# A change to a kernel

A Trainium2 kernel in Tile for eight cores. Each change is traced through the code before it is run; then its result is given, and at the end why.

## The inputs

From the reference program:

~~~python
D_MODEL = 1024
BATCH = 1
SEQ = 512
DEPTH = 2
D_MIX = D_MODEL
SB_HEAD_DIM = 64
SB_HEADS = (D_MIX // 2) // SB_HEAD_DIM
SB_WIDTH = SB_HEADS * SB_HEAD_DIM
SB_BLOCK = 128
GLA_HEADS = 4
GLA_DV = (D_MIX // 2) // GLA_HEADS
GLA_DK = GLA_DV // 2
GLA_K_WIDTH = GLA_HEADS * GLA_DK
GLA_V_WIDTH = GLA_HEADS * GLA_DV
GLA_RANK = 16
GLA_GATE_NORM = 16.0
GLA_CHUNK = 64
D_IN_PROJ = 3 * SB_WIDTH + 2 * GLA_K_WIDTH + 2 * GLA_V_WIDTH + GLA_RANK
N_GROUPS = 4
EXPERTS_PER_GROUP = 8
TOP_K_IN_GROUP = 2
D_EXPERT = 256
N_MOD = 6
EPS = 1e-6
kernel_name = "hybrid_sb_gla_hmoe_adaln"
_drawn_inputs = setup_float32
def setup_float32(seed: int = 0) -> dict:
    key = jax.random.key(0)
    ks = jax.random.split(key, 20)
    f32 = jnp.float32
    nrm = lambda k, shape, s: jax.random.normal(k, shape, f32) * s
    L, D = DEPTH, D_MODEL
    return {
        "x": nrm(ks[0], (BATCH, SEQ, D), 1.0),
        "c": nrm(ks[1], (BATCH, D), 1.0),
        "w_ada": nrm(ks[2], (L, D, N_MOD * D), 0.5 * D ** -0.5),
        "b_ada": nrm(ks[3], (L, N_MOD * D), 0.02),
        "norm_mix": 1.0 + nrm(ks[4], (L, D), 0.02),
        "norm_ffn": 1.0 + nrm(ks[5], (L, D), 0.02),
        "w_in": nrm(ks[6], (L, D, D_IN_PROJ), D ** -0.5),
        "w_gk2": nrm(ks[7], (L, GLA_RANK, GLA_K_WIDTH), GLA_RANK ** -0.5),
        "b_gk": 2.0 + nrm(ks[8], (L, GLA_K_WIDTH), 0.1),
        "q_gain": 1.0 + nrm(ks[9], (L, SB_HEAD_DIM), 0.02),
        "k_gain": 1.0 + nrm(ks[10], (L, SB_HEAD_DIM), 0.02),
        "gla_gain": 1.0 + nrm(ks[11], (L, GLA_DV), 0.02),
        "w_out": nrm(ks[12], (L, D_MIX, D), D_MIX ** -0.5),
        "w_router_grp": nrm(ks[13], (L, D, N_GROUPS), D ** -0.5),
        "b_router_grp": nrm(ks[14], (L, N_GROUPS), 0.01),
        "w_router_exp": nrm(ks[15], (L, D, N_GROUPS * EXPERTS_PER_GROUP), D ** -0.5),
        "b_router_exp": nrm(ks[16], (L, N_GROUPS * EXPERTS_PER_GROUP), 0.01),
        "w_gate": nrm(ks[17], (L, N_GROUPS, EXPERTS_PER_GROUP, D, D_EXPERT), D ** -0.5),
        "w_up": nrm(ks[18], (L, N_GROUPS, EXPERTS_PER_GROUP, D, D_EXPERT), D ** -0.5),
        "w_down": nrm(ks[19], (L, N_GROUPS, EXPERTS_PER_GROUP, D_EXPERT, D), D_EXPERT ** -0.5),
    }
def setup_float32(seed=0):
    import zlib
    import numpy as np
    out = dict(_drawn_inputs(seed))
    spreads = {}
    factors = {'norm_mix': 4.057,
     'norm_ffn': 3.149,
     'b_gk': 3.142,
     'q_gain': 8.0,
     'k_gain': 7.466,
     'gla_gain': 7.547,
     'b_router_grp': 5.635,
     'b_router_exp': 4.292}
    for name, (base, spread) in spreads.items():
        noise = np.random.default_rng([zlib.crc32(name.encode()), seed]).standard_normal(out[name].shape)
        drawn = base * np.exp(spread * noise) if base else spread * noise
        out[name] = __import__('jax').numpy.asarray(drawn.astype(out[name].dtype))
    for name, factor in factors.items():
        out[name] = (out[name] * factor).astype(out[name].dtype)
    return out
def setup_inputs():
    return {k: jnp.asarray(v).astype(jnp.bfloat16) for k, v in setup_float32(0).items()}
~~~

## The kernel

This version passes the check below. Parts that the changes do not touch are left out, as marked.

~~~python
import numpy as np
from concourse import mybir, bass
from concourse.kernels.custom_comms.mesh import (
    tile_mesh_allgather_device,
    tile_mesh_alltoall_device,
)
F32 = mybir.dt.float32
F16 = mybir.dt.float16
BF = mybir.dt.bfloat16
I32 = mybir.dt.int32
ACT = mybir.ActivationFunctionType
OP = mybir.AluOpType
AX = mybir.AxisListType
# ... lines 14 to 17 left out
CAP = 64
# ... lines 19 to 27 left out
def _tables():
    i = np.arange(128)
    a, b = i[:, None], i[None, :]
    same = (a // 64) == (b // 64)
    parts = {
        "ident": (a == b) * 1.0,
# ... lines 34 to 44 left out
        "iota": np.broadcast_to(np.arange(64)[None, :] - BIG, (128, 64)),
# ... lines 46 to 51 left out
def kernel(tc, ins, outs):
    nc = tc.nc
    ve, te, gp, sy = nc.vector, nc.tensor, nc.gpsimd, nc.sync
    tab_np, off = _tables()
    table = nc.inline_tensor(tab_np, name="tables16")
    with tc.sbuf_pool(name="sb", bufs=1) as pool, tc.sbuf_pool(name="wk", bufs=1) as wk, tc.psum_pool(
        name="ps", bufs=8
    ) as pp, tc.manual_schedule(
        engines={mybir.EngineType.PE, mybir.EngineType.Activation, mybir.EngineType.DVE}
    ):
        def ps(dt=F32):
            n = 512 if dt == F32 else 1024
            return pp.tile([128, n], dt, name="ps", tag="ps")
        def after(later, earlier, sync=True):
            cls = mybir.DependencyClass.Sync if sync else mybir.DependencyClass.NoSync
            tc.add_manual_dep(
                later.ins, earlier.ins.name, mybir.DependencyInfo(cls, mybir.DependencyReason.DATA), reason="gate"
            )
        sc = nc.scalar
        act_set = sc.preload_act_table_set
        def warm(n, dep=None):
            p = ps()
            for i in range(n):
                m = te.matmul(p[:], wz[:, 0:128], wz[:], start=True, stop=True)
                if i == 0 and dep is not None:
                    after(m, dep)
        def exchange(pairs):
            with tc.collective(
                replica_groups=GROUPS, shared_outs=[o for o, _, _ in pairs], sems=len(pairs)
            ) as cc:
                inc = [
                    cc.remote_dma_broadcast_einops(o, i, remote_sem=cc.sems[n], **kw)
                    for n, (o, i, kw) in enumerate(pairs)
                ]
                for n, (o, i, kw) in enumerate(pairs):
# ... lines 87 to 94 left out
        cb = pool.tile([128, 1], BF, name="cb")
        sy.dma_start(out=cb[:], in_=ins["c"][0].rearrange("(p o) -> p o", o=1))
        wa = [pool.tile([128, 6144], BF, name=f"wa{l}", tag=f"tW{l}") for l in range(2)]
# ... lines 98 to 100 left out
        T = {k: tab[:, o : o + n] for k, (o, n) in off.items()}
        xb = pool.tile([128, 4, 1024], BF, name="xb", tag="tC")
# ... lines 103 to 105 left out
        vecs = pool.tile([128, 128], BF, name="vecs")
# ... lines 107 to 115 left out
        wo = [None, None]
        wgu = [None, None]
        wd = [None, None]
        gqk = [pool.tile([128, 2, 64], BF, name=f"gqk{l}") for l in range(2)]
        small = [pool.tile([128, 68], BF, name=f"small{l}") for l in range(2)]
        wrf = [pool.tile([128, 8, 36], BF, name=f"wrf{l}") for l in range(2)]
        brr = [pool.tile([1, 36], BF, name=f"brr{l}") for l in range(2)]
        def load_win(l):
            wi[l] = pool.tile([128, 8, 528], BF, name=f"wi{l}", tag="wi")
# ... lines 125 to 143 left out
        def load_small(l):
            s = small[l]
            hh = pid // 2
            gp.memset(s[0:64, 0:64], 0.0)
            sy.dma_start(out=s[0:16, 0:64], in_=ins["w_gk2"][l][:, bass.ds(hh * 64, 64)])
            sy.dma_start(out=s[16:17, 0:64], in_=ins["b_gk"][l : l + 1, bass.ds(hh * 64, 64)])
            sy.dma_start(out=gqk[l][:, 0], in_=ins["q_gain"][l : l + 1, :].to_broadcast([128, 64]))
            sy.dma_start(out=gqk[l][:, 1], in_=ins["k_gain"][l : l + 1, :].to_broadcast([128, 64]))
# ... lines 152 to 163 left out
        def load_wout(l):
            wo[l] = pool.tile([128, 8, 128], BF, name=f"wo{l}", tag="wo")
            for h in range(2):
                sy.dma_start(
                    out=wo[l][h * 64 : h * 64 + 64],
                    in_=ins["w_out"][l][h * 512 : h * 512 + 512, :].rearrange("(r p) c -> p r c", p=64),
                )
        def load_exp(l, gate=None):
            wgu[l] = pool.tile([128, 4, 8, 512], BF, name=f"wgu{l}", tag="wgu")
            wd[l] = pool.tile([128, 4, 2, 1024], BF, name=f"wd{l}", tag="wd")
            for e in range(4):
                for o, nm in ((0, "w_gate"), (256, "w_up")):
# ... lines 176 to 179 left out
                    if gate is not None:
                        after(d, gate)
                d = sy.dma_start(out=wd[l][:, e], in_=ins["w_down"][l, 0, e].rearrange("(k p) f -> p k f", p=128))
                if gate is not None:
                    after(d, gate)
# ... lines 185 to 188 left out
        gp.tensor_copy(idf[:], T["ident"])
        idb = pool.tile([128, 128], BF, name="idb")
        gp.tensor_copy(idb[:], T["ident"])
        tricf = pool.tile([128, 258], F32, name="tricf")
        gp.tensor_copy(tricf[:, 0:128], T["tric"])
        gp.tensor_copy(tricf[:, 128:256], T["suffc"])
        gp.tensor_copy(tricf[:, 256:258], T["chunk"])
        onesf = pool.tile([128, 128], F32, name="onesf")
        gp.memset(onesf[:], 1.0)
        ones16 = pool.tile([128, 128], F16, name="ones16")
        gp.memset(ones16[:], 1.0)
        def rsqrt(out, in_, n, tmp):
            ve.tensor_scalar(tmp, in_, 1.0 / n, EPS, op0=OP.mult, op1=OP.add)
# ... lines 202 to 206 left out
        ve.tensor_scalar(csg[:, 0:1], csg[:, 0:1], 1.0, None, op0=OP.add)
# ... lines 208 to 214 left out
        def gemv(name, jobs, dsts):
            n = len(jobs)
            p = ps()
            for i, (l, j) in enumerate(jobs):
# ... lines 219 to 223 left out
            def send():
                ve.tensor_reduce(
                    mp[:], p[:, 0 : 2 * n].rearrange("p (n t) -> p n t", t=2), axis=AX.X, op=OP.add
                )
                tile_mesh_allgather_device(tc, mg[:], mp[:], "R p f -> S p R f", replica_groups=GROUPS)
            def finish():
                ms = pool.tile([128, n], F32, name=f"ms{name}")
                got = ve.tensor_reduce(ms[:], mg[:].rearrange("p r f -> p f r"), axis=AX.X, op=OP.add)
                o = 0
                for l, j0, j1 in dsts:
                    w = j1 - j0
                    ve.tensor_tensor(mods[:, l, j0:j1], ms[:, o : o + w], vT2[:, l, j0:j1], op=OP.add)
                    o += w
                return got
# ... lines 238 to 240 left out
        pvv = ps(BF)
        te.transpose(pvv[:, 0:128], vecs[:], idb[:])
        ve.tensor_copy(vT[:], pvv[:, 0:128])
        xTb = pool.tile([128, 8, 512], BF, name="xTb", tag="wd")
# ... lines 245 to 248 left out
        for t in range(4):
            p = ps(BF)
# ... lines 251 to 253 left out
        for ts in ((0, 1), (2, 3)):
            for t in ts:
                if t < 2:
                    sqj = wk.tile([128, 1024], BF, name="sqj", tag="f2k", bufs=2)
                    sc.activation(sqj[:], xb[:, t], ACT.Square, accum_out=ss0[:, t : t + 1])
            for t in ts:
                (ve.tensor_copy if t % 2 == 0 else sc.copy)(
                    xTb[:, :, t * 128 : (t + 1) * 128], pxs[t][:].rearrange("p (k n) -> p k n", k=8)
                )
        warm(10)
# ... lines 264 to 266 left out
        def fullgain(dst, l, sc_chunk, nrm):
            ve.scalar_tensor_tensor(
# ... lines 269 to 272 left out
                op0=OP.add,
# ... lines 274 to 276 left out
        after(sy.dma_start(out=wa[0][:, 2048:6144], in_=ins["w_ada"][0][:, 2048:6144]), gotA)
# ... lines 278 to 295 left out
        def shift_copy(sr):
            srt = wk.tile([2, 528], F32, name="sr")
            (ve.tensor_copy if not srn else sc.copy)(srt[:, 0:512], sr[0][0:2, :])
            (ve.tensor_copy if not srn else sc.copy)(srt[:, 512:528], sr[1][0:2, 0:16])
            sr0s.append(srt)
            srn.append(1)
        def shift_bcast():
            sr = sr0s.pop()
            pb_, pc = ps(), ps()
            te.matmul(pb_[:], onesf[0:2, :], sr[:, 0:512], start=True, stop=True)
            te.matmul(pc[:, 0:16], onesf[0:2, :], sr[:, 512:528], start=True, stop=True)
            sc.copy(shw[:, 0:512], pb_[:])
            sc.copy(shw[:, 512:528], pc[:, 0:16])
        sk = pool.tile([128, 8], F32, name="sk")
        sqk = pool.tile([128, 64], F32, name="sqk")
        qk32 = pool.tile([128, 2, 4, 64], F32, name="qk32")
        gate = pool.tile([128, 2, 256], F32, name="gate")
        ggb = []
        ly = [0]
# ... lines 315 to 322 stand in the diff
        lr2 = pool.tile([128, 4, 64], F16, name="lr2")
        gp.memset(lr2[:], 0.0)
        gp.memset(lr2[:, :, 16:17], 1.0)
        def evac1(t, pb, plr, rs):
            ve.scalar_tensor_tensor(
                p1[:, t, 0:512], pb[t][:], rs[:, t : t + 1], shw[:, 0:512], op0=OP.mult, op1=OP.add
            )
            if t < 3:
                evac2(t)
            for h in range(2):
                sc.activation(
                    sqk[:],
# ... lines 335 to 338 left out
        def evac2(t):
            ve.tensor_tensor(qk32[:, 1, t], p1[:, t, 64:128], ggb[ly[0]][:], op=OP.mult)
            ve.tensor_scalar(gate[:, 1, t * 64 : t * 64 + 64], p1[:, t, 192:256], -30.0, None, op0=OP.max)
        def evac_lr(plr, rs):
            for t in range(4):
                ve.scalar_tensor_tensor(
                    lrf[:, t],
                    plr[:, t * 16 : t * 16 + 16],
                    rs[:, t : t + 1],
                    shw[:, 512:528],
                    op0=OP.mult,
                    op1=OP.add,
# ... lines 351 to 361 left out
        xT = pool.tile([128, 512], F32, name="xT")
        ve.tensor_copy(xT[:].unsqueeze(1), xTb[:, bass.ds(pv, 1), :])
        for t in (2, 3):
            sqj = wk.tile([128, 1024], BF, name="sqj", tag="f2k", bufs=2)
# ... lines 366 to 369 left out
        def proj0(k, t):
            for i, h in enumerate((hhi, hlo)):
# ... lines 372 to 393 left out
        warm(8)
        finB = [None]
        own = pool.tile([128, 2, 6], F32, name="own")
        ownG = pool.tile([128, 2, 2], F32, name="ownG")
        cst = pool.tile([128, 2, 36], F32, name="cst")
        wrof = pool.tile([128, 2, 36], BF, name="wrof")
        idb1 = pool.tile([128, 1], BF, name="idb1")
        gp.memset(idb1[:], 1.0)
        sf2 = pool.tile([128, 2, 8, 2], F16, name="sf2")
        def router_const(l):
            p = ps()
            for k in range(8):
                for i in range(2):
                    te.matmul(
                        p[:, 0:36],
                        sf2[:, l, k, i : i + 1].to_broadcast([128, 128]),
# ... lines 410 to 414 left out
            sc.copy(cst[:, l], p[:, 0:36])
# ... lines 416 to 422 left out
        def mods_finish():
            finB[0]()
            fullgain(Gm, 1, 1, 48)
            for l in range(2):
                fullgain(Gf, l, 4, 56)
            for l in range(2):
                ve.tensor_copy(
                    own[:, l, :].unsqueeze(2),
                    mods[:, l].rearrange("p (c d) -> p c d", c=6)[:, :, bass.ds(pv, 1)],
                )
                ve.tensor_copy(ownG[:, l, 0:1], Gm[:, l, bass.ds(pv, 1)])
                ve.tensor_copy(ownG[:, l, 1:2], Gf[:, l, bass.ds(pv, 1)])
            for l in range(2):
                ve.tensor_copy(wrof[:, l], wrf[l][:, bass.ds(pv, 1), :].rearrange("p a b -> p (a b)"))
                ve.tensor_copy(sf2[:, l, :, 0], mods[:, l, 24:32])
# ... lines 438 to 445 stand in the diff
                with tc.For_i(1, 512 // CAP, 1):
                    ve.tensor_scalar(iot[:], iot[:], float(CAP), None, op0=OP.add)
                    with tc.For_i(0, 4, 1) as e:
                        oh = wk.tile([128, 4, CAP], F16, name="ohx", tag="az", bufs=3)
                        ve.tensor_tensor(
                            oh[:],
                            iot[:].unsqueeze(1).to_broadcast([128, 4, CAP]),
                            posm[:]
                            .rearrange("p (t e) -> p t e", t=4)[:, :, bass.ds(e, 1)]
                            .to_broadcast([128, 4, CAP]),
                            op=OP.is_equal,
                        )
                        pw = wk.tile([128, 4, CAP], F16, name="pwx", tag="az", bufs=3)
                        ve.tensor_tensor(
                            pw[:], oh[:], cmb[:, :, bass.ds(e, 1)].to_broadcast([128, 4, CAP]), op=OP.mult
                        )
# ... lines 462 to 468 stand in the diff
                                te.matmul(
                                    p[0:64, :],
                                    oh[:, t],
                                    rT[:, 4 * n : 4 * n + 4, t * 128 : (t + 1) * 128],
                                    start=t == 0,
                                    stop=t == 3,
                                )
                            sc.copy(xs[:, n * 512 : (n + 1) * 512], p[0:64, :])
                        p = ps(F16)
                        for k in range(8):
                            te.transpose(
                                p[:, k * 64 : (k + 1) * 64], xs[:, k * 128 : (k + 1) * 128], T["ident"][0:64, 0:64]
                            )
                        xg = wk.tile([128, 8, CAP], F16, name="xgx", tag="az", bufs=3)
                        ve.tensor_tensor(
                            xg[:],
                            p[:, 0:512].rearrange("p (k s) -> p k s", k=8),
                            mods[:, l, 24:32].unsqueeze(2).to_broadcast([128, 8, CAP]),
                            op=OP.add,
# ... lines 488 to 497 left out
                        si = wk.tile([64, 256], F32, name="six", tag="si", bufs=2)
                        ve.tensor_scalar(si[:], p[0:64, 0:256], -30.0, None, op0=OP.max)
                        sc.activation(si[:], si[:], ACT.Exp, scale=-1.0)
                        sc.activation(si[:], si[:], ACT.Ln, bias=1.0)
                        sc.activation(si[:], si[:], ACT.Exp, scale=-1.0)
                        ve.tensor_tensor(si[:], si[:], p[0:64, 0:256], op=OP.mult)
                        act = wk.tile([64, 256], F16, name="actx", tag="act", bufs=2)
                        ve.tensor_tensor(act[:], si[:], p[0:64, 256:512], op=OP.mult)
                        p = ps(F16)
                        for f in range(2):
                            te.transpose(
                                p[:, f * 64 : (f + 1) * 64], act[:, f * 128 : (f + 1) * 128], T["ident"][0:64, 0:64]
# ... lines 510 to 516 stand in the diff
                                te.matmul(
                                    p[0:64, :],
                                    aT[:, f],
                                    wd[l][:, bass.ds(e, 1), f, n * 512 : (n + 1) * 512].rearrange(
                                        "p a n -> p (a n)"
                                    ),
                                    start=f == 0,
                                    stop=f == 1,
                                )
                            sc.copy(yc[:, n * 512 : (n + 1) * 512], p[0:64, :])
                        p = ps(F16)
                        for t in range(4):
                            te.transpose(p[0:64, t * 128 : (t + 1) * 128], pw[:, t], T["ident"])
                        pst = wk.tile([64, 512], F16, name="pstx", tag="at16")
# ... lines 531 to 543 stand in the diff
            if l == 1:
                ly[0] = 1
                rs1 = pool.tile([128, 4], F32, name="rs1")
# ... lines 547 to 552 stand in the diff
                plr = ps()
                for t in range(4):
                    for k in range(8):
                        lh = rA[:, t // 2, k, (t % 2) * 128 : (t % 2) * 128 + 128]
                        te.matmul(pb[t][:], lh, wi[1][:, k, 0:512], start=k == 0, stop=k == 7)
                        te.matmul(
                            plr[:, t * 16 : t * 16 + 16],
                            lh,
                            wi[1][:, k, 512:528],
                            start=k == 0,
                            stop=k == 7,
                        )
                    if t < 3:
                        evac1(t, pb, plr, rs1)
                evac1(3, pb, plr, rs1)
                evac_lr(plr, rs1)
                warm(4)
            if l == 0:
                ngains = []
                for i in range(2):
# ... lines 573 to 581 stand in the diff
            split_lr()
            evac2(3)
            pl = ps(F16)
            for t in range(4):
                te.transpose(pl[0:64, t * 128 : (t + 1) * 128], lr2[:, t], T["ident"])
            lrT = wk.tile([64, 512], F16, name="lrT")
            sc.copy(lrT[:], pl[0:64, 0:512])
            U = gate
            gr = p1[:, :, 192:256]
            rkv = rk[:].rearrange("p (t h) -> p t h", h=2)
            qn, kn = qk32[:, 0], qk32[:, 1]
            if l == 0:
                K2 = wk.tile([128, 4, 128], F16, name="K2")
                Q2 = wk.tile([128, 4, 192], F16, name="Q2")
                ve.tensor_tensor(kn, kn, rkv[:, :, 1:2].to_broadcast([128, 4, 64]), op=OP.mult)
                sc.copy(K2[:, :, 0:64], kn)
                ve.tensor_tensor(qn, p1[:, :, 0:64], rkv[:, :, 0:1].to_broadcast([128, 4, 64]), op=OP.mult)
                sc.copy(Q2[:, :, 0:64], qn)
                ve.tensor_tensor(K2[:, :, 64:128], kn, K2[:, :, 0:64], op=OP.subtract)
                gp.tensor_copy(Q2[:, :, 64:128], Q2[:, :, 0:64])
                ve.tensor_tensor(Q2[:, :, 128:192], qn, Q2[:, :, 0:64], op=OP.subtract)
            else:
                qkn = wk.tile([128, 4, 128], F16, name="qkn")
                ve.tensor_tensor(
                    qkn[:, :, 64:128], kn, rkv[:, :, 1:2].to_broadcast([128, 4, 64]), op=OP.mult
                )
                ve.tensor_tensor(
                    qkn[:, :, 0:64], p1[:, :, 0:64], rkv[:, :, 0:1].to_broadcast([128, 4, 64]), op=OP.mult
                )
            if l == 0:
                warm(2)
            pg = ps()
            for t in range(4):
                te.matmul(
                    pg[:, t * 64 : (t + 1) * 64],
                    lrT[:, t * 128 : (t + 1) * 128],
                    small[l][0:64, 0:64],
# ... lines 619 to 624 left out
            if l == 0:
                warm(2)
            pq, pk = ps(F16), ps(F16)
            if l == 0:
                for t in range(4):
                    te.transpose(pk[:, t * 128 : (t + 1) * 128], K2[:, t], T["ident"])
                for t in range(4):
                    te.transpose(pq[:, t * 128 : (t + 1) * 128], Q2[:, t, 0:128], T["ident"])
                for t in range(4):
                    te.transpose(pq[0:64, 512 + t * 128 : 512 + (t + 1) * 128], Q2[:, t, 128:192], T["ident"])
# ... lines 635 to 638 left out
                sc.copy(qT[0:64, 512:1024], pq[0:64, 512:1024])
            else:
                for t in range(4):
                    te.transpose(pk[0:64, t * 128 : (t + 1) * 128], qkn[:, t, 64:128], T["ident"])
                for t in range(4):
                    te.transpose(pq[0:64, t * 128 : (t + 1) * 128], qkn[:, t, 0:64], T["ident"])
                ve.tensor_copy(kT[0:64, :], pk[0:64, 0:512])
                ve.tensor_copy(qT[0:64, 0:512], pq[0:64, 0:512])
            warm(4)
            lg = wk.tile([128, 256], DT, name=f"lg{l}", tag="lg")
            ve.scalar_tensor_tensor(lg[:], U[:, 0], -1.0, pg[:, 0:256], op0=OP.mult, op1=OP.min)
            tA_, tB_, tC_ = (
                (tricf[:, 0:128], tricf[:, 128:256], tricf[:, 256:258])
                if l == 0
                else (T["tric"], T["suffc"], T["chunk"])
# ... lines 654 to 669 left out
            def clamp(i):
                n = banks[i][0]
                az = wk.tile([128, 512], F32, name="az", tag="az", bufs=3)
# ... lines 673 to 685 left out
            def spmax_b(i):
# ... lines 687 to 689 left out
                ve.tensor_tensor(
                    dg, dg, T["mdiag"].unsqueeze(1).to_broadcast([128, len(parts), 128]), op=OP.mult
# ... lines 692 to 695 left out
            def suffix(i, mid=None):
                n, parts = banks[i]
                s = ps()
                for kb, o in parts:
                    te.matmul(s[:, o : o + 512 - kb * 128], T["negtri"], sps[kb], start=True, stop=kb == 3)
                    for k2 in range(kb + 1, 4):
                        te.matmul(
                            s[:, o + (k2 - kb) * 128 : o + 512 - kb * 128],
                            T["negone"],
                            sps[k2],
                            start=False,
                            stop=k2 == 3,
# ... lines 708 to 710 left out
                if mid is not None:
                    mid()
                dg = w[:].rearrange("p (a b) -> p a b", a=2)[:, 0 : len(parts), 0:128]
                ve.tensor_tensor(
                    dg, dg, T["mincl"].unsqueeze(1).to_broadcast([128, len(parts), 128]), op=OP.mult
# ... lines 716 to 729 left out
            e13 = wk.tile([128, 512], F32, name="e13", tag="f2k", bufs=2)
# ... lines 731 to 744 left out
            gp.tensor_tensor(v3(kw[:]), p1[:, :, 320:384], v3(e13[:, 256:512]), op=OP.mult)
            if l == 0:
# ... lines 747 to 749 left out
                gp.tensor_copy(vhl[:, 0], v32)
                gp.tensor_tensor(vhl[:, 1], v32, vhl[:, 0], op=OP.subtract)
                vts = [lambda t: vhl[:, 0, t], lambda t: vhl[:, 1, t]]
            else:
                gv = wk.tile([128, 4, 128], F16, name="gv")
                gp.tensor_copy(gv[:], p1[:, :, 384:512])
                v16 = wk.tile([128, 4, 64], F16, name="v16")
                gp.tensor_copy(v16[:], p1[:, :, 128:192])
# ... lines 758 to 764 left out
            qdT = wk.tile([64, 512], F32, name="qdT")
            kiT = wk.tile([64, 512], F32, name="kiT")
            sc.copy(qdT[:], pqd[0:64, :])
            softplus(1)
            ve.tensor_copy(kiT[:], pki[0:64, :])
            if l == 0:
                qdm = qdT
            else:
                qdm = wk.tile([64, 512], F16, name="qdm")
                gp.tensor_copy(qdm[:], qdT[:])
# ... lines 775 to 786 left out
            for t in range(4):
                te.matmul(
                    psc[:, t * 128 : (t + 1) * 128],
                    kiT[:, t * 128 : (t + 1) * 128],
                    qdT[:, t * 128 : (t + 1) * 128],
# ... lines 792 to 799 left out
            gp.tensor_tensor(v3(U[:, 1]), v3(U[:, 1]), gr, op=OP.mult)
            pdu = ps()
            for t in range(4):
                ops_ = [(T["diff"], v(t)) for v in vts]
                if t:
                    ops_ += [(T["carry"], v(t - 1)) for v in vts]
                for n, (a_, b_) in enumerate(ops_):
# ... lines 807 to 813 left out
            for n in range(1, 8):
# ... lines 815 to 819 left out
                else:
                    ve.scalar_tensor_tensor(
                        st[:], sts[m][:], dec[:, m : m + 1], kvp, op0=OP.mult, op1=OP.add
# ... lines 823 to 832 left out
                if n == 2:
                    ve.tensor_tensor(
                        scT[:],
                        psc[:].rearrange("p (t n) -> p t n", t=4),
                        T["mgla"].unsqueeze(1).to_broadcast([128, 4, 128]),
# ... lines 838 to 840 left out
            sc.copy(du[:, 0].rearrange("p t d -> p (t d)"), pdu[:, 0:256])
# ... lines 842 to 880 left out
            def obps(t):
                ve.scalar_tensor_tensor(
                    ob_[:, t, 64:128],
# ... lines 884 to 893 left out
            for t in range(4):
                for n, v in enumerate(vts):
                    te.matmul(
                        po[0:64, t * 128 : (t + 1) * 128],
                        v(t),
                        T["ident"],
# ... lines 900 to 914 left out
            for t in (0, 1):
                te.transpose(pot[:, t * 128 : (t + 1) * 128], ob_[:, t], idn)
            for n in range(len(vts)):
                po_add(n, 0)
            for t in (2, 3):
                te.transpose(pot[:, t * 128 : (t + 1) * 128], ob_[:, t], idn)
            chi = pool.tile([128, 512], F16, name="chi")
            sc.copy(chi[0:64, :], po[0:64, :])
            if l == 0:
                sc.activation(chi[64:128, :], pot[64:128, 0:512], ACT.Copy, scale=ngain[64:128, :])
            else:
                ve.tensor_scalar(chi[64:128, :], pot[64:128, 0:512], ngain[64:128, :], None, op0=OP.mult)
            srcs = [chi]
            if l == 0:
                clo = pool.tile([128, 512], F16, name="clo")
                ve.tensor_tensor(clo[0:64, :], po[0:64, :], chi[0:64, :], op=OP.subtract)
                ve.scalar_tensor_tensor(
                    clo[64:128, :],
                    pot[64:128, :],
                    ngain[64:128, :],
# ... lines 935 to 937 left out
                )
                srcs.append(clo)
            rc = [
                pool.tile([128, 2, 8, 256], F16, name=f"rc{i}", tag="t" + "AB"[i])
                for i in range(len(srcs))
            ]
            exchange(
                [
                    (rc[i][:, h], srcs[i][:, h * 256 : h * 256 + 256], AG)
                    for h in range(2)
                    for i in range(len(srcs))
                ]
# ... lines 950 to 990 stand in the diff
            rT = pool.tile([128, 8, 512], F16, name="rT", tag="tC")
            exchange([(stg[:, h], sts_[:, h], AG) for h in range(2)] + [(rT[:], at16[:], AG)])
            router_const(l)
            if l == 0:
                srp = shift_rows(1)
            lgt = wk.tile([128, 4, 37], F32, name="lgt")
            for h in range(2):
                red = ve.tensor_reduce(
                    lgt[:, 2 * h : 2 * h + 2].rearrange("p t f -> p (t f)"),
                    stg[:, h].rearrange("p r f -> p f r"),
                    axis=AX.X,
                    op=OP.add,
                )
            rs = wk.tile([128, 4], F32, name="rs")
            rst = wk.tile([128, 4], F32, name="rst")
            rsqrt(rs[:], lgt[:, :, 36], 1024.0, rst[:])
            warm(7, red)
# ... lines 1008 to 1010 left out
            ve.tensor_tensor(
                lo[:], lgt[:, :, 0:36], rs[:].unsqueeze(2).to_broadcast([128, 4, 36]), op=OP.mult
            )
            ve.tensor_tensor(lo[:], lo[:], cst[:, l].unsqueeze(1).to_broadcast([128, 4, 36]), op=OP.add)
# ... lines 1015 to 1017 left out
            gmb = gm[:].unsqueeze(2).to_broadcast([128, 4, 4])
            ve.tensor_tensor(pen[:], lo[:, :, 0:4], gmb, op=OP.is_lt)
            em = wk.tile([128, 4, 32], F32, name="em")
            ve.scalar_tensor_tensor(
                em[:].rearrange("p t (g e) -> p t g e", g=4),
                pen[:].unsqueeze(3).to_broadcast([128, 4, 4, 8]),
# ... lines 1024 to 1026 left out
                op1=OP.add,
# ... lines 1028 to 1034 left out
            ve.tensor_tensor(
                mk16[:], emo[:], m8[:, :, 1].unsqueeze(2).to_broadcast([128, 4, 4]), op=OP.is_ge
            )
            ppos = ps()
            te.matmul(
                ppos[:, 0:16], T["pretri"], mk16[:].rearrange("p t e -> p (t e)"), start=True, stop=False
            )
            for t in range(3):
                te.matmul(
                    ppos[:, (t + 1) * 4 : 16],
                    ones16[:],
                    mk16[:, t : t + 1, :].to_broadcast([128, 3 - t, 4]),
                    start=False,
# ... lines 1048 to 1054 stand in the diff
                -BIG,
                ppos[:, 0:16],
                op0=OP.mult,
                op1=OP.add,
# ... lines 1059 to 1073 stand in the diff
            )
            dm = wk.tile([128, 4], F32, name="dm")
            ve.tensor_tensor(dm[:], m8[:, :, 1], m8[:, :, 0], op=OP.subtract)
            gd = wk.tile([128, 4, 4], F32, name="gd")
            ve.tensor_tensor(gd[:], lo[:, :, 0:4], gmb, op=OP.subtract)
            ge = wk.tile([128, 4, 4], F32, name="ge")
            sc.activation(ge[:], gd[:], ACT.Exp)
            sc.activation(dm[:], dm[:], ACT.Exp)
            sc.activation(cmb[:], cmb[:], ACT.Exp)
            gs = wk.tile([128, 4], F32, name="gs")
            ve.tensor_reduce(gs[:], ge[:], axis=AX.X, op=OP.add)
            ve.tensor_scalar(dm[:], dm[:], 1.0, None, op0=OP.add)
# ... lines 1086 to 1088 left out
            ve.tensor_tensor(cmb[:], cmb[:], cw[:].unsqueeze(2).to_broadcast([128, 4, 4]), op=OP.mult)
            ve.reciprocal(rst[:], rs[:])
            cmr = wk.tile([128, 4, 4], F32, name="cmr")
            ve.tensor_tensor(cmr[:], cmb[:], rst[:].unsqueeze(2).to_broadcast([128, 4, 4]), op=OP.mult)
            xg = pool.tile([128, 8, 256], F16, name="xg", tag="tB")
            pgs = [ps() for _ in range(4)]
            for t in range(4):
                for k in range(8):
                    te.matmul(
                        pgs[k // 2][:, (k % 2) * 256 : (k % 2) * 256 + 256],
                        rT[:, k, t * 128 : (t + 1) * 128],
                        oh[:, 4 * t : 4 * t + 4].rearrange("p e s -> p (e s)"),
# ... lines 1101 to 1103 left out
            for k in range(8):
                p = pgs[k // 2][:, (k % 2) * 256 : (k % 2) * 256 + 256]
                if k in (0, 1, 4, 5):
                    ve.tensor_scalar(xg[:, k], p, mods[:, l, 24 + k : 25 + k], None, op0=OP.add)
# ... lines 1108 to 1116 left out
            PW = wk.tile([128, 16, CAP], F16, name="PW", tag="az", bufs=3)
            ve.tensor_tensor(
                PW[:],
                oh[:],
                cmr[:].rearrange("p t e -> p (t e)").unsqueeze(2).to_broadcast([128, 16, CAP]),
# ... lines 1122 to 1124 left out
            ycs = []
            acts16 = []
            def gate_up(pr, k0, k1, p):
                for k in range(k0, k1):
                    for h in range(2):
                        e = 2 * pr + h
                        te.matmul(
                            p[h * 64 : h * 64 + 64, :],
                            xg[:, k, e * 64 : (e + 1) * 64],
                            wgu[l][:, e, k],
                            start=k == 0,
                            stop=k == 7,
                        )
            def swiglu(p):
                si = wk.tile([128, 256], F32, name="si", bufs=2)
                sc.activation(si[:], p[:, 0:256], ACT.Silu)
                act = wk.tile([128, 256], F16, name="act", bufs=2)
                ve.tensor_tensor(act[:], si[:], p[:, 256:512], op=OP.mult)
                return act
            def act_t(act):
                pt = ps(F16)
                for f in range(2):
                    te.transpose(pt[:, f * 128 : (f + 1) * 128], act[:, f * 128 : (f + 1) * 128], T["ident"])
                aT = wk.tile([128, 2, 128], F16, name="aT", bufs=2)
                ve.tensor_copy(aT[:].rearrange("p f s -> p (f s)"), pt[:, 0:256])
                return aT
            def down(pr, aT):
                yc = wk.tile([128, 1024], F16, name="yc", bufs=2)
                for n in range(2):
                    p = ps()
                    for f in range(2):
                        for h in range(2):
                            te.matmul(
                                p[h * 64 : h * 64 + 64, :],
                                aT[:, f, h * 64 : (h + 1) * 64],
                                wd[l][:, 2 * pr + h, f, n * 512 : (n + 1) * 512],
                                start=f == 0,
                                stop=f == 1,
                            )
                    (sc.copy if n == 0 else ve.tensor_copy)(yc[:, n * 512 : (n + 1) * 512], p[:])
                ycs.append(yc)
            pga, pgb = ps(), ps()
            gate_up(0, 0, 8, pga)
            cnt = nc.values_load(
                cni[0:1, 0:1],
                min_val=0,
# ... lines 1171 to 1176 stand in the diff
                for t in range(4):
                    te.transpose(
                        p[:, t * 128 : (t + 1) * 128],
                        PW[:, 4 * t + 2 * p2 : 4 * t + 2 * p2 + 2].rearrange("p e s -> p (e s)"),
                        T["ident"],
                    )
# ... lines 1183 to 1208 stand in the diff
                for h in range(2):
                    cc.wait_inc(cc.sems[h], inc[h], acquire=[yrecv[:, h]])
            if l == 0:
                act_set("natural_log_exp_and_others")
                shift_bcast()
                rA = pool.tile([128, 2, 8, 256], F16, name="rA", tag="tB")
# ... lines 1215 to 1221 stand in the diff
                xo16 = pool.tile([128, 512], BF, name="xo16", tag="a16m")
                pf = [ps(BF), ps(BF)]
                xf = pool.tile([128, 4, 128], BF, name="xf")
                ro_ = pool.tile([128, 4, 8, 128], BF, name="ro_", tag="tC")
                outs_ = [ro_[:, 2 * h : 2 * h + 2] for h in range(2)]
            with tc.collective(replica_groups=GROUPS, shared_outs=outs_, sems=len(outs_)) as cc:
                inc = []
                for h in range(2):
                    hs = slice(h * 256, h * 256 + 256)
                    p = ps()
                    for k in range(8):
                        te.matmul(p[:, 0:256], T["ident"], yrecv[:, h, k], start=k == 0, stop=k == 7)
                    ve.scalar_tensor_tensor(
                        (xT if l == 0 else xo16)[:, hs],
                        p[:, 0:256],
                        own[:, l, 5:6],
                        xT[:, hs],
                        op0=OP.mult,
                        op1=OP.add,
                    )
                    if l == 0:
                        ve.tensor_scalar(a16m[:, hs], xT[:, hs], ownG[:, 1, 0:1], None, op0=OP.mult)
                        sc.activation(x2[:, hs], xT[:, hs], ACT.Square)
                        inc.append(
                            cc.remote_dma_broadcast_einops(rA[:, h], a16m[:, hs], remote_sem=cc.sems[h], **AG)
                        )
                    else:
# ... lines 1249 to 1254 left out
                        last = sc.copy(
                            xf[:, 2 * h : 2 * h + 2].rearrange("p t d -> p (t d)"), pf[h][:, 0:256]
                        )
                        inc.append(
                            cc.remote_dma_broadcast_einops(
                                ro_[:, 2 * h : 2 * h + 2],
                                xf[:, 2 * h : 2 * h + 2],
                                remote_sem=cc.sems[h],
                                repeat="R p t d -> S p t R d",
                            )
                        )
                if l == 0:
                    for t in range(4):
# ... lines 1268 to 1274 stand in the diff
                    ve.tensor_copy(ssp[:], pss[:, 0:4])
                    inc.append(cc.remote_dma_broadcast_einops(ssg[:], ssp[:], remote_sem=cc.sems[2], **AG))
                for n, o in enumerate(outs_):
                    cc.wait_inc(cc.sems[n], inc[n], acquire=[o])
            if l == 1:
                for h in range(2):
                    st_ = sy.dma_start(
                        out=outs[0][0, h * 256 : h * 256 + 256].rearrange("(t p) d -> p t d", p=128),
                        in_=ro_[:, 2 * h : 2 * h + 2].rearrange("p t r d -> p t (r d)"),
                    )
                    if h == 0:
                        after(st_, last)
~~~

## The check

Each version is built for the chip and then run in the instruction-level simulator with its race detector on. The run must end, and the outputs must be finite and agree with the reference within bounds. A version can fail by a data race, a semaphore race, a deadlock, NaN or inf, wrong values, a read of memory that it has not written, or a refusal by the build. The simulator fills memory that was never written with NaN and refuses most reads of bytes that still belong to an earlier tile. Tile gives a tile its slot at its first write; tiles of one tag take their slots in the order in which the code first writes them, while other ready work may be reordered; a deadlock over slots is found when the kernel is built.

## Change 1, to the kernel above

~~~diff
--- before.py
+++ after.py
@@ -315,8 +315,10 @@
         for l in range(2):
             g_ = pool.tile([128, 64], F32, name=f"ggb{l}")
             ggb.append(g_)
-        def gains(l):
-            gp.tensor_scalar(ggb[l][:], gqk[l][:, 0], 0.125, None, op0=OP.mult)
+        def gains(l, gate=None):
+            g0 = gp.tensor_scalar(ggb[l][:], gqk[l][:, 0], 0.125, None, op0=OP.mult)
+            if gate is not None:
+                after(g0, gate)
             gp.tensor_tensor(ggb[l][:], ggb[l][:], gqk[l][:, 1], op=OP.mult)
         gains(0)
         lrf = pool.tile([128, 4, 16], F32, name="lrf")
@@ -438,8 +440,7 @@
                 ve.tensor_tensor(sf2[:, l, :, 1], mods[:, l, 24:32], sf2[:, l, :, 0], op=OP.subtract)
             load_win(1)
             load_small(1)
-            gains(1)
-        def overflow(l, cnt, posm, cmb, rs, rT, ysend):
+        def overflow(l, h, cnt, posm, cmb, rs, rT, ysend):
             with tc.If(cnt > CAP, preferred_fallthrough_block=False):
                 iot = wk.tile([128, CAP], F16, name="iot")
                 ve.tensor_copy(iot[:], T["iota"])
@@ -462,7 +463,7 @@
                         ve.tensor_tensor(
                             oh[:], oh[:], rs[:].unsqueeze(2).to_broadcast([128, 4, CAP]), op=OP.mult
                         )
-                        xs = wk.tile([64, 1024], F16, name="xs", tag="yc", bufs=2)
+                        xs = wk.tile([64, 1024], F16, name="xs", tag="qdT")
                         for n in range(2):
                             p = ps()
                             for t in range(4):
@@ -510,7 +511,7 @@
                             )
                         aT = wk.tile([128, 2, 64], F16, name="aTx", tag="aT", bufs=2)
                         ve.tensor_copy(aT[:].rearrange("p f s -> p (f s)"), p[:, 0:128])
-                        yc = wk.tile([64, 1024], F16, name="ycx", tag="yc", bufs=2)
+                        yc = wk.tile([64, 1024], F16, name="ycx", tag="kiT")
                         for n in range(2):
                             p = ps()
                             for f in range(2):
@@ -531,13 +532,14 @@
                         sc.copy(pst[:], p[0:64, 0:512])
                         for k in range(8):
                             p = ps()
-                            te.matmul(p[:], yc[:, k * 128 : (k + 1) * 128], pst[:], start=True, stop=True)
-                            ve.tensor_tensor(
-                                ysend[:, :, k],
-                                ysend[:, :, k],
-                                p[:].rearrange("p (h n) -> p h n", h=2),
-                                op=OP.add,
+                            te.matmul(
+                                p[:, 0:256],
+                                yc[:, k * 128 : (k + 1) * 128],
+                                pst[:, h * 256 : h * 256 + 256],
+                                start=True,
+                                stop=True,
                             )
+                            ve.tensor_tensor(ysend[:, h, k], ysend[:, h, k], p[:, 0:256], op=OP.add)
         for l in range(2):
             DT = F32 if l == 0 else F16
             idn = idf[:] if l == 0 else T["ident"]
@@ -547,6 +549,7 @@
                 ss = pool.tile([128, 4], F32, name="ss1")
                 got = ve.tensor_reduce(ss[:], ssg[:].rearrange("p r f -> p f r"), axis=AX.X, op=OP.add)
                 rsqrt(rs1[:], ss[:], 1024.0, ss[:])
+                gains(1, got)
                 load_exp(1, got)
                 load_wout(1)
                 pb = [ps() for t in range(4)]
@@ -573,9 +576,12 @@
                     ng_ = pool.tile([128, 1], F32, name=f"ngain{i}")
                     ngains.append(ng_)
             ob_ = pool.tile([128, 4, 128], DT, name=f"obp{l}", tag="obp")
-            gp.memset(ob_[:], 0.0)
+            m_ = gp.memset(ob_[:], 0.0)
             ngain = ngains[l]
-            gp.tensor_copy(ngain[64:128, :], small[l][64:128, 66:67])
+            g_ = gp.tensor_copy(ngain[64:128, :], small[l][64:128, 66:67])
+            if l == 1:
+                after(m_, got)
+                after(g_, got)
             v3 = lambda a: a.rearrange("p (t d) -> p t d", t=4)
             rk = wk.tile([128, 8], F32, name="rk")
             rsqrt(rk[:], sk[:], 64.0, sk[:])
@@ -950,41 +956,53 @@
             )
             if l == 0:
                 mods_finish()
-            warm(16)
+            warm(16 if l == 0 else 10)
             alo = wk.tile([128, 512], F16, name="alo")
             x2 = wk.tile([128, 512], BF, name="x2b")
             a16 = wk.tile([128, 512], F16, name="a16")
             sts_ = wk.tile([128, 2, 74], F32, name="sts_")
             at16 = wk.tile([128, 512], F16, name="at16")
             pat = ps(F16)
-            for h in range(2):
+            pys = [ps(), ps()]
+            def outproj(h, i):
+                for k in range(8):
+                    te.matmul(
+                        pys[h][:, 0:256],
+                        wo[l][:, k],
+                        rc[i][:, h, k],
+                        start=i == 0 and k == 0,
+                        stop=i == len(rc) - 1 and k == 7,
+                    )
+            def update(h):
                 hs = slice(h * 256, h * 256 + 256)
-                py = ps()
-                for i, r_ in enumerate(rc):
-                    for k in range(8):
-                        te.matmul(
-                            py[:, 0:256],
-                            wo[l][:, k],
-                            r_[:, h, k],
-                            start=i == 0 and k == 0,
-                            stop=i == len(rc) - 1 and k == 7,
-                        )
                 ve.scalar_tensor_tensor(
-                    xT[:, hs], py[:, 0:256], own[:, l, 2:3], xT[:, hs], op0=OP.mult, op1=OP.add
+                    xT[:, hs], pys[h][:, 0:256], own[:, l, 2:3], xT[:, hs], op0=OP.mult, op1=OP.add
                 )
                 ve.tensor_scalar(a16[:, hs], xT[:, hs], ownG[:, l, 1:2], None, op0=OP.mult)
                 sc.activation(x2[:, hs], xT[:, hs], ACT.Square)
                 ve.scalar_tensor_tensor(
                     alo[:, hs], xT[:, hs], ownG[:, l, 1:2], a16[:, hs], op0=OP.mult, op1=OP.subtract
                 )
+            def stat(h):
                 pst = ps()
                 for j in range(2):
                     sl = slice((2 * h + j) * 128, (2 * h + j + 1) * 128)
+                    te.matmul(pst[:, j * 37 + 36 : j * 37 + 37], x2[:, sl], idb1[:], start=True, stop=True)
                     te.matmul(pst[:, j * 37 : j * 37 + 36], a16[:, sl], wrof[:, l], start=True, stop=False)
                     te.matmul(pst[:, j * 37 : j * 37 + 36], alo[:, sl], wrof[:, l], start=False, stop=True)
-                    te.matmul(pst[:, j * 37 + 36 : j * 37 + 37], x2[:, sl], idb1[:], start=True, stop=True)
                 ve.tensor_copy(sts_[:, h], pst[:, 0:74])
-            for t in range(4):
+            for i in range(len(rc)):
+                outproj(0, i)
+            update(0)
+            outproj(1, 0)
+            stat(0)
+            if len(rc) > 1:
+                outproj(1, 1)
+            update(1)
+            for t in (0, 1):
+                te.transpose(pat[:, t * 128 : (t + 1) * 128], a16[:, t * 128 : (t + 1) * 128], T["ident"])
+            stat(1)
+            for t in (2, 3):
                 te.transpose(pat[:, t * 128 : (t + 1) * 128], a16[:, t * 128 : (t + 1) * 128], T["ident"])
             sc.copy(at16[:], pat[:, 0:512])
             stg = pool.tile([128, 2, 8, 74], F32, name="stg", tag="tA")
@@ -1048,7 +1066,7 @@
                     stop=t == 2,
                 )
             warm(3)
-            posm = wk.tile([128, 16], F32, name="posm")
+            posm = wk.tile([128, 16], F16, name="posm")
             ve.scalar_tensor_tensor(
                 posm[:],
                 mk16[:].rearrange("p t e -> p (t e)"),
@@ -1059,15 +1077,14 @@
             )
             oh = wk.tile([128, 16, CAP], F16, name="oh", tag="az", bufs=3)
             for t in range(4):
-                for e in range(4):
-                    ve.tensor_scalar(
-                        oh[:, 4 * t + e],
-                        T["iota"],
-                        posm[:, 4 * t + e : 4 * t + e + 1],
-                        rs[:, t : t + 1],
-                        op0=OP.is_equal,
-                        op1=OP.mult,
-                    )
+                o_ = oh[:, 4 * t : 4 * t + 4]
+                ve.tensor_tensor(
+                    o_,
+                    T["iota"].unsqueeze(1).to_broadcast([128, 4, CAP]),
+                    posm[:, 4 * t : 4 * t + 4].unsqueeze(2).to_broadcast([128, 4, CAP]),
+                    op=OP.is_equal,
+                )
+                ve.tensor_scalar(o_, o_, rs[:, t : t + 1], None, op0=OP.mult)
             cmb = wk.tile([128, 4, 4], F32, name="cmb")
             ve.tensor_tensor(
                 cmb[:], emo[:], m8[:, :, 0].unsqueeze(2).to_broadcast([128, 4, 4]), op=OP.subtract
@@ -1171,6 +1188,7 @@
                 max_val=512,
             )
             act0 = swiglu(pga)
+            gate_up(1, 0, 4, pgb)
             PS = []
             for p2 in range(2):
                 p = ps(F16)
@@ -1183,26 +1201,32 @@
                 s_ = pool.tile([128, 512], F16, name=f"PS{p2}")
                 sc.copy(s_[:], p[:, 0:512])
                 PS.append(s_)
-            gate_up(1, 0, 5, pgb)
             aT0 = act_t(act0)
-            gate_up(1, 5, 8, pgb)
+            gate_up(1, 4, 8, pgb)
             act1 = swiglu(pgb)
             down(0, aT0)
             aT1 = act_t(act1)
             down(1, aT1)
             yrecv = pool.tile([128, 2, 8, 256], F16, name="yrecv", tag="tW1")
             ysend = pool.tile([128, 2, 8, 256], F16, name="ysend", tag="tW0")
-            for k in range(8):
-                p = ps()
-                for pr in range(2):
-                    te.matmul(p[:], ycs[pr][:, k * 128 : (k + 1) * 128], PS[pr][:], start=pr == 0, stop=pr == 1)
-                (sc.copy if k % 2 else ve.tensor_copy)(
-                    ysend[:, :, k], p[:].rearrange("p (h n) -> p h n", h=2)
-                )
-            overflow(l, cnt, posm, cmb, rs, rT, ysend)
             with tc.collective(replica_groups=GROUPS, shared_outs=[yrecv[:, h] for h in range(2)], sems=2) as cc:
                 inc = []
                 for h in range(2):
+                    for k2 in range(4):
+                        p = ps()
+                        for k in (2 * k2, 2 * k2 + 1):
+                            for pr in range(2):
+                                te.matmul(
+                                    p[:, (k % 2) * 256 : (k % 2) * 256 + 256],
+                                    ycs[pr][:, k * 128 : (k + 1) * 128],
+                                    PS[pr][:, h * 256 : h * 256 + 256],
+                                    start=pr == 0,
+                                    stop=pr == 1,
+                                )
+                        (sc.copy if k2 % 2 else ve.tensor_copy)(
+                            ysend[:, h, 2 * k2 : 2 * k2 + 2].rearrange("p k n -> p (k n)"), p[:]
+                        )
+                    overflow(l, h, cnt, posm, cmb, rs, rT, ysend)
                     inc.append(
                         cc.remote_dma_broadcast_einops(yrecv[:, h], ysend[:, h], remote_sem=cc.sems[h], **A2A)
                     )
@@ -1215,7 +1239,7 @@
                 a16m = pool.tile([128, 512], F16, name="a16m")
                 ssg = pool.tile([128, 8, 4], F32, name="ssg")
                 ssp = pool.tile([128, 4], F32, name="ssp")
-                x2 = wk.tile([128, 512], F32, name="x2", tag="f2k", bufs=2)
+                x2 = wk.tile([128, 512], BF, name="x2b")
                 pss = ps()
                 outs_ = [rA[:, 0], rA[:, 1], ssg[:]]
             else:
@@ -1268,7 +1292,7 @@
                         te.matmul(
                             pss[:, t : t + 1],
                             x2[:, t * 128 : (t + 1) * 128],
-                            onesf[:, 0:1],
+                            idb1[:],
                             start=True,
                             stop=True,
                         )
~~~

### Trace

1. The diff, hunk by hunk.
 - `gains(l, gate=None)`: optional Sync dependency on the first Pool op writing `ggb[l]`.
 - `mods_finish`: `gains(1)` removed. `overflow` gains `h`; `xs` moves to tag `qdT`, `ycx` to tag `kiT`; its last matmul and add cover one half of `ysend`.
 - l == 1: `gains(1, got)` added; `m_` and `g_` (Pool writes of `ob_` and `ngain`) gated on `got`.
 - Output projection: split into `outproj`, `update`, `stat`; banks `pys[0]`, `pys[1]`, two `pst`, `pat`; statistics matmuls reordered; `warm` shorter.
 - `posm` becomes F16; `oh` built by one compare and one multiply per t.
 - `gate_up(1, 0, 4, pgb)` moves ahead of the `PS` transposes.
 - `ysend` filled per half inside the collective, `overflow` called once per half.
 - Late `x2` becomes BF under name `x2b`; its matmul uses `idb1`.

2. `ggb[1]`. Its reader is `evac2`: `ve.tensor_tensor(qk32[:, 1, t], p1[:, t, 64:128], ggb[ly[0]][:], op=OP.mult)`. Is it written first? `ly[0] = 1`, then `got`, then `gains(1, got)`, and only then `evac1(0..3)`. `gqk[1]` comes from `load_small(1)`, still called in `mods_finish` at l = 0. The second Pool op reads `ggb[l]`, so it follows the gated one. The DVE read follows through tile dependencies.

3. Gates on `m_` and `g_`. `got` is bound in the l == 1 block above this point, and the gate is tested with `if l == 1`. `got` is a DVE reduction of `ssg`, which layer 0's last collective fills. Can that reduction need the gated Pool work? It precedes every layer 1 use of `ob_`, `ngain` and `ggb[1]`, so there is no cycle.

4. PSUM in the output projection. In first-write order the tiles are `pys[0]`, `pys[1]`, `pst` of `stat(0)`, `pat`, `pst` of `stat(1)`: five of eight banks if none were freed. For l = 0, `outproj(0,0)` starts at k = 0 with `start=True`, and `outproj(0,1)` ends at k = 7 with `stop=True`. `pys[1]` stays open between `outproj(1,0)` and `outproj(1,1)` while `stat(0)` uses start flags. Does that clear its partial sums? By the Trainium skill's PSUM page, a first-matmul flag clears written-bits only in its own 2 KiB bank, and `pst` is another bank. For l = 1, `len(rc)` is 1, so `outproj(1, 0)` both starts and stops and the second call is skipped.

5. Flags inside `stat`. For j = 0, column 36 is started and finished; then columns 0:36 start with `a16` and accumulate `alo` with `start=False`. Nothing starts between these last two. For j = 1, column 73 starts, clearing bits over finished columns but not their data; columns 37:73 then start and accumulate. All 74 columns are written before `ve.tensor_copy(sts_[:, h], pst[:, 0:74])`.

6. Engine order under the manual schedule, l = 0. PE: outproj 0, outproj(1,0), stat(0), outproj(1,1), transposes 0 and 1, stat(1), transposes 2 and 3. DVE: update(0), copy of `sts_[:, 0]`, update(1), copy of `sts_[:, 1]`. ACT: square 0, square 1, `at16` copy. stat(0) needs update(0), which needs only outproj 0; update(1) needs outproj(1,1), after stat(0), whose copy precedes update(1) on DVE. The early transposes read `a16` columns 0:256, written by update(0). No cycle.

7. `posm` in F16. Is it exact? The line gives pos − BIG for a selected token and pos otherwise. BIG's definition is left out, but `iota` already holds −BIG..−BIG+63 as distinct F16 integers, and `iot` in `overflow` is F16 too and climbs by 64 seven times to 511 − BIG. Selected values lie in that same integer range, and unselected counts from 0 to 512 are exact in F16. Equality therefore gives the same one-hot.

8. New `oh`. For t = 0, `o_` is [128,4,64]; iota is broadcast on the middle axis, posm columns 0:4 on the last. At t = 3 the slice is 12:16. The multiply uses `rs[:, t : t + 1]`, a legal [128,1] scalar. All inputs start at partition 0, so the Vector-engine quadrant warning does not apply. `PW` still multiplies by `cmr`, which divides `rs` out.

9. `pgb` earlier. Banks `pgs` (4), `pga` and `pgb` make 6; the xg copies that free `pgs` precede `gate_up(0)` and depend on no later PE work. k runs 0–3 then 4–7: `start` at 0, `stop` at 7, once each. The transposes between land in another bank.

10. `ysend` per half. h = 0, k2 = 0: k = 0 fills p columns 0:256 with pr 0 and 1, then k = 1 fills 256:512. The second group's start comes after the first has finished, so only bits of finished data are cleared. The copy targets `ysend[:, 0, 0:2]`, 512 elements on both sides; k2 = 3 reaches k = 6 and 7. The h = 1 loop reads `PS[pr][:, 256:512]`. All 2 × 8 × 256 elements are written before each half's send.

11. Slots in `overflow`. `ycs` holds both slots of `yc` (bufs=2) until the h = 1 matmuls, so using tag `yc` in `overflow(l, 0, ...)` would block. `xs` and `ycx` are on `qdT` and `kiT` instead: [64,1024] F16 is 2048 B per partition, equal to [64,512] F32. Are those slots free? The last printed readers of `qdT` and `kiT` are attention work before `rc` is exchanged; at l = 0 `qdm` aliases `qdT`, also in attention, whose result `chi` precedes the send. Of the three `az` slots, `PW`'s last reader is the PS transposes, and `oh` is finished earlier. `si`, `act` and `aT` tiles have been consumed before `ysend`, and `pstx` takes `at16` after its exchange.

12. Overflow result. For half h the product is yc columns k·128 by `pst[:, h * 256 : h * 256 + 256]`, added to `ysend[:, h, k]` with one PSUM input. `iot` is reset from `T["iota"]` in each call, so the second call starts again at block 1. `posm`, `cmb`, `rs`, `rT` are not rewritten between the calls.

13. Send of half 0 against later writes. The DMA reads `ysend[:, 0]`; h = 1 writes only `ysend[:, 1]`. Can the conditional inside the collective break it? Its body issues no collective operation and touches no `cc.sems`; both waits still come after both sends with one `inc[h]` per `cc.sems[h]`. A send waits for peers' readiness of `yrecv`, whose tag `tW1` differs from `ysend`'s `tW0`, and that readiness needs no result of the block. How the builder treats a branch there is not printed.

14. Late `x2`. Layer 0's first `x2b` is read by `stat` matmuls long before the second is written, and layer 1's follows the `pss` matmuls. `x2` and `idb1` are both BF, K = 128, output [128,1] per t. Rounding the squares averages over 1024 terms, and the other norm already squares into BF.

15. Ranking. No fault follows from the printed lines. The riskiest new access is the `overflow` call for half 0 while both `ycs` tiles are still needed. It is closed by `tag="qdT"` and `tag="kiT"`, whose earlier tiles are finished. The conditional inside the collective remains the chief uncertainty. The forecast is a pass.

Verdict before the run: it passes the check (chance of passing: 70 in 100).

### Result

The version passed the check.

## Why change 1 passed

A near version deadlocked:

~~~text
concourse.bass_interp.DeadlockException: Deadlock detected!
Tile xs_1401 (needed by I-1368, BassTileConditionalBlock from kernel.py::444) is waiting for a slot of tag 'yc' of pool 'wk' (bufs=2); all of that tag's slots are held by yc_1309, yc_1327.
If the tiles on a line above must be live at the same time, raise bufs= for their tag or give some of them another tag.
Core 0, ins I-1487, InstRemoteDMABroadcastHostgenTriggerAnt from kernel.py::1231 deadlocked waiting for instruction I-1483, InstTensorTensor from kernel.py::542 to complete in instruction I-1487
[cut]
~~~

From that version to this one:

~~~diff
--- before.py
+++ after.py
@@ -464,5 +464,5 @@
                             oh[:], oh[:], rs[:].unsqueeze(2).to_broadcast([128, 4, CAP]), op=OP.mult
                         )
-                        xs = wk.tile([64, 1024], F16, name="xs", tag="yc", bufs=2)
+                        xs = wk.tile([64, 1024], F16, name="xs", tag="qdT")
                         for n in range(2):
                             p = ps()
@@ -512,5 +512,5 @@
                         aT = wk.tile([128, 2, 64], F16, name="aTx", tag="aT", bufs=2)
                         ve.tensor_copy(aT[:].rearrange("p f s -> p (f s)"), p[:, 0:128])
-                        yc = wk.tile([64, 1024], F16, name="ycx", tag="yc", bufs=2)
+                        yc = wk.tile([64, 1024], F16, name="ycx", tag="kiT")
                         for n in range(2):
                             p = ps()
@@ -988,6 +988,6 @@
                 for j in range(2):
                     sl = slice((2 * h + j) * 128, (2 * h + j + 1) * 128)
+                    te.matmul(pst[:, j * 37 + 36 : j * 37 + 37], x2[:, sl], idb1[:], start=True, stop=True)
                     te.matmul(pst[:, j * 37 : j * 37 + 36], a16[:, sl], wrof[:, l], start=True, stop=False)
-                    te.matmul(pst[:, j * 37 + 36 : j * 37 + 37], x2[:, sl], idb1[:], start=True, stop=True)
                     te.matmul(pst[:, j * 37 : j * 37 + 36], alo[:, sl], wrof[:, l], start=False, stop=True)
                 ve.tensor_copy(sts_[:, h], pst[:, 0:74])
~~~

The riskiest spot is `overflow(l, h, ...)`, now called inside the `for h in range(2)` loop. After the call for the first half, the second half still reads `ycs[pr][:, k * 128 : (k + 1) * 128]`. Both tiles in `ycs` come from tag "yc" with `bufs=2`, so that tag has no slot left while the first call runs. The lines that keep it right are `tag="qdT"` for `xs` and `tag="kiT"` for `ycx`. Their slots last served attention tiles, and the printed uses of those end before `rc` is exchanged.

The near version kept `tag="yc", bufs=2` on both. Its message names the pair: `xs_1401` waits for a slot of 'yc', held by `yc_1309` and `yc_1327`. Those could be released only after the second half's matmuls, which the code puts behind the conditional block needing `xs_1401`. The stuck send I-1487 waits on I-1483, the `tensor_tensor` at the end of `overflow`. The old order called `overflow` once, after all eight `ysend` columns, so `ycs` was finished by then.

The rule, a tile waits until its tag has a free slot, is stated by the message. The near diff also moves the `x2` matmul ahead of the `a16`/`alo` pair; the message does not concern it, and what it alone prevents is not run.

On a chip. No chip run of this version is shown, and a pass in the simulator leaves that open.

The trace in hindsight. The forecast was right. Step 11 decided it: both "yc" slots stay held until the second half's matmuls, and the two attention tags are free and of equal size, 1024 × 2 = 512 × 4 = 2048 bytes.

Step 7 is false at "unselected counts from 0 to 512 are exact in F16" only if counts could pass 2048; they cannot, so it stands. Step 10's last sentence is false as worded: the code puts half 0's send ahead of half 1's matmuls and copies, so the elements of half 1 need not be written when half 0 is sent; what the code gives is that each half is complete before its own send.

Step 7 rested on the left-out definition of BIG, and step 13 left open how the builder treats a branch inside the collective. The pass settles that the build accepts this branch and that values stay within the check's bounds. Step 5 found the order inside `stat` sound without asking what the earlier order did.

To carry over. When a block is moved between two uses of tiles that fill every slot of a tag, check that nothing inside the block first writes a tile of that same tag; borrow a tag of equal size whose last reader is already past.
